# A change to a kernel

A Trainium2 kernel in raw Bass. Each change is traced through the code before it is run; then its result is given, and at the end why.

## The inputs

From the reference program:

~~~python
D_MODEL = 1024
BATCH = 1
SEQ = 512
DEPTH = 2
GRID_W = 64
CTX_LEN = 256
D_MIX = D_MODEL
BRANCH_W = D_MIX // 2
A_HEADS = 8
A_QK = BRANCH_W // (2 * A_HEADS)
A_V = 2 * A_QK
CONV_W = 3
C_HEADS = 8
C_HEAD_DIM = BRANCH_W // C_HEADS
NA_KH = 8
NA_KW = 16
D_GROUPS = 8
D_GROUP_W = BRANCH_W // D_GROUPS
Q_BLOCK = 128
ROPE_BASE = 10000.0
EPS = 1e-6
N_EVEN = (DEPTH + 1) // 2
N_ODD = DEPTH // 2
EVEN_IN = 8 * BRANCH_W
ODD_IN = 6 * BRANCH_W
DEPTH_2 = 1
SSD_HEADS = 8
SSD_HEAD_DIM = 64
SSD_D = SSD_HEADS * SSD_HEAD_DIM
SSD_GROUPS = 2
SSD_STATE = 128
SSD_CONV = 4
SSD_CHUNK = 128
SSD_CONV_DIM = SSD_D + 2 * SSD_GROUPS * SSD_STATE
SSD_COLS = SSD_D + SSD_CONV_DIM + SSD_HEADS
RWKV_HEADS = 8
RWKV_HEAD_DIM = 64
RWKV_D = RWKV_HEADS * RWKV_HEAD_DIM
DECAY_LORA = 64
AAA_LORA = 64
GATE_LORA = 128
RWKV_COLS = 3 * RWKV_D + DECAY_LORA + AAA_LORA + GATE_LORA
RWKV_GN_EPS = 64e-5
D_MIX_2 = SSD_D + RWKV_D
D_IN = SSD_COLS + RWKV_COLS
D_FF = 2816
FFN_CONV = 3
NORM_EPS = 1e-6
def setup_inputs(seed=0):
    out = dict(first_inputs(seed))
    for name, value in second_inputs(seed + 1).items():
        if name != "x":
            out[name + "_2"] = value
    return out
def setup_inputs(seed=0):
    import zlib
    import numpy as np
    out = dict(_drawn_inputs(seed))
    spreads = {}
    factors = {'lam_a': 8.0,
     'rpb_c': 6.343,
     'ssd_conv_b_2': 3.525,
     'ssd_d_2': 3.027,
     'rwkv_w2_2': 8.0,
     'rwkv_a0_2': 4.118,
     'rwkv_k_k_2': 3.667,
     'rwkv_k_a_2': 2.803,
     'rwkv_ln_w_2': 3.634,
     'rwkv_ln_b_2': 8.0,
     'ffn_conv_b_2': 3.793}
    for name, (base, spread) in spreads.items():
        noise = np.random.default_rng([zlib.crc32(name.encode()), seed]).standard_normal(out[name].shape)
        drawn = base * np.exp(spread * noise) if base else spread * noise
        out[name] = __import__('jax').numpy.asarray(drawn.astype(out[name].dtype))
    for name, factor in factors.items():
        out[name] = (out[name] * factor).astype(out[name].dtype)
    return out
~~~

## The kernel

This version passes the check below. Parts that the changes do not touch are left out, as marked.

~~~python
from contextlib import ExitStack
import concourse.bass as bass
import numpy as np
from concourse import mybir
F32 = mybir.dt.float32
F32R = mybir.dt.float32r
ALU = mybir.AluOpType
ACT = mybir.ActivationFunctionType
AX = mybir.AxisListType
P = 128
D = 1024
KD = D // P
S = 512
L = 256
TX = S // P
TC = L // P
NT = TX + TC
ST = S + L
# ... lines 19 to 26 left out
C_HEADS = 8
C_HD = 64
GRID_W = 64
ROWS = S // GRID_W
NA_KW = 16
BIAS_SLOTS = 2 * ROWS - 2
# ... lines 33 to 40 left out
    def __init__(self, eng, sem, base=0):
        self.eng, self.sem, self.base, self.n = eng, sem, base, 0
# ... lines 43 to 49 left out
class Env:
# ... lines 51 to 54 left out
    def semaphore(self, name):
# ... lines 56 to 64 left out
def bank(env, b, width=BANK, at=0):
    return env.PS[:, b * BANK + at : b * BANK + at + width]
CW = 256
PASSES = ((0, 0), (0, 1), (1, 0))
class Ring:
    def __init__(self, env, name, source, chunks, ahead=False):
        self.env, self.nc, self.source, self.chunks = env, env.nc, source, chunks
        self.hi_done, self.lo_done = env.semaphore(name + "_hi_done"), env.semaphore(name + "_lo_done")
# ... lines 73 to 93 left out
    def prefetch_next(self, sp, source, counted=False):
# ... lines 95 to 99 left out
    def hi(self, act, i, s, freed=None):
# ... lines 101 to 103 left out
        self.nc.scalar.copy(self.env.parts[s][:, 0], self.env.raw[s][:]).then_inc(self.hi_done, 1)
    def lo(self, pool, c, s):
        pool.wait_ge(self.hi_done, c + 1)
        env = self.env
        self.nc.gpsimd.tensor_tensor(env.parts[s][:, 1], env.raw[s][:], env.parts[s][:, 0].bitcast(F32), ALU.subtract).then_inc(
            self.lo_done, 1)
# ... lines 110 to 116 left out
        env = self.env
# ... lines 118 to 126 left out
        env = self.env
# ... lines 128 to 136 left out
def stage_norm(env, name, streams, xs, tmp, ring, loads=()):
    nc = env.nc
    tiles = sum(s[1] for s in streams)
    with ExitStack() as ctx:
        sem = lambda n: env.semaphore(f"{name}_{n}")
        ss = ctx.enter_context(nc.sbuf_tensor(f"{name}_ss", [P, tiles], F32))
        squares, mean_ready, root_ready, scaled, dve_step = sem("squares"), sem("mean"), sem("root"), sem("scaled"), sem("step")
        turned, read, hi_done = sem("turned"), sem("read"), sem("hi_done")
        lo_even, lo_odd = sem("lo_even"), sem("lo_odd")
        each = [(x, t, t0 + t) for x, n, t0, _g, _s in streams for t in range(n)]
        half = each[: tiles // 2], each[tiles // 2 :]
        jobs = [(s, k) for k in range(KD) for s in streams]
# ... lines 149 to 152 left out
        with nc.Block() as block:
# ... lines 154 to 158 left out
            def _(act):
# ... lines 160 to 165 left out
                for j, ((x, n, t0, _g, _s), k) in enumerate(jobs):
                    act.wait_ge(read, j + 1)
                    nc.scalar.copy(env.tok[:, 0, k, t0 * P : (t0 + n) * P], tmp[:, j % 4, 0 : n * P]).then_inc(hi_done, 1)
            @block.gpsimd
            def _(pool):
                for s in range(2):
                    ring.lo(pool, s, s)
                for j in range(0, len(jobs), 2):
                    pool.wait_ge(hi_done, j + 1)
                    nc.gpsimd.tensor_tensor(*lo_operands(j), ALU.subtract).then_inc(lo_even, 1)
            @block.vector
            def _(dve):
# ... lines 178 to 183 left out
                nc.vector.tensor_scalar(ss[:], ss[:], 1.0 / D, EPS, ALU.mult, ALU.add).then_inc(mean_ready, 1)
# ... lines 185 to 189 left out
                def lo(j):
                    dve.wait_ge(hi_done, j + 1)
                    nc.vector.tensor_tensor(*lo_operands(j), ALU.subtract).then_inc(lo_odd, 1)
                for j, ((x, n, t0, gain, shift), k) in enumerate(jobs):
                    dve.wait_ge(turned, j + 1)
                    if j >= 4:
                        dve.wait_ge(lo_odd if j % 2 else lo_even, (j - 4) // 2 + 1)
# ... lines 197 to 214 left out
def stage_out(env, name, streams, mix, source, Y, following):
    nc = env.nc
    jobs = [(x, t, t0 + t, gate) for x, n, t0, gate in streams for t in range(n)]
# ... lines 218 to 221 left out
    with ExitStack() as ctx:
        sem = lambda n: env.semaphore(f"{name}_{n}")
        sb = lambda n, shape: ctx.enter_context(nc.sbuf_tensor(f"{name}_{n}", shape, F32))
        ss, total, junk = sb("ss", [P, tiles, NC]), sb("total", [P, tiles, 1]), sb("junk", [P, CW])
        hi_done, lo_done, product, read, squared = sem("mix_hi"), sem("mix_lo"), sem("product"), sem("read"), sem("squared")
        mean_ready, root_ready, step, gated = sem("mean"), sem("root"), sem("step"), sem("gated")
        ring = Ring(env, name, source, NC)
        with nc.Block() as block:
# ... lines 230 to 241 left out
            def _(act):
                ring.hi(act, 0, 0)
                for k in range(KD):
                    nc.scalar.copy(env.tok[:, 0, k, :], mix[k]).then_inc(hi_done, 1)
                    if k == 3:
                        ring.hi(act, 0, 1)
                for n, (c, t) in enumerate(units):
# ... lines 249 to 257 left out
            def _(pe):
# ... lines 259 to 265 left out
                for n, (c, t) in enumerate(units):
# ... lines 267 to 274 left out
            def _(dve):
                st = Steps(dve, step)
                for k in range(KD):
                    dve.wait_ge(hi_done, k + 1)
                    nc.vector.tensor_tensor(env.tok[:, 1, k, :], mix[k], env.tok[:, 0, k, :].bitcast(F32), ALU.subtract).then_inc(lo_done, 1)
                for n, (c, t) in enumerate(units):
# ... lines 281 to 283 left out
                st.link(nc.vector.tensor_reduce(total[:], ss[:], AX.X, ALU.add))
                nc.vector.tensor_scalar(total[:, :, 0], total[:, :, 0], 1.0 / D, EPS, ALU.mult, ALU.add).then_inc(mean_ready, 1)
# ... lines 286 to 288 left out
                for x, t, at, _g in jobs:
# ... lines 290 to 292 left out
MOD_FIRST, MOD_LATE, MW = 8, 16, CW // 4
def mod_product(env, b, cond, slot):
    for k in range(KD):
        for j in range(4):
            m = env.nc.tensor.matmul(
                env.PS[32 * j : 32 * (j + 1), b * BANK : b * BANK + MW], cond[:, k, :], slot[:, k, j * MW : (j + 1) * MW],
                start=k == 0, stop=k == KD - 1)
    return m
def mod_columns(env, b, mod_row, chunks):
    halves = env.ident[:].rearrange("p (k x) -> p k x", x=2 * 32)
    for i, n in enumerate(chunks):
        for h in range(2):
            out = env.PS[h * MW : (h + 1) * MW, b * BANK + 4 * i : b * BANK + 4 * (i + 1)].rearrange("p (k r) -> p k r", r=2)
            m = env.nc.tensor.matmul(out, mod_row[:, n * MW : (n + 1) * MW], halves[:, :, 32 * h : 32 * h + 2], start=True, stop=True)
    return m
def mod_rows(env, b, mod_row, first, r):
    for i in range(2):
        out = bank(env, b + i).rearrange("p (c j x) -> p c j x", c=2, j=4)
        rows = mod_row[:, (first + 2 * i) * MW : (first + 2 * i + 2) * MW].rearrange("p (c x) -> p c x", x=MW)
# ... lines 312 to 315 left out
def stage_even_front(env, name, ring, pT, vN, tok_at):
    nc, A = env.nc, env.A
    COPIED, MULTIPLIED = EVEN_CHUNKS
    SLOTS = 4
    TILES = 2 * (COPIED + MULTIPLIED)
    with ExitStack() as ctx:
        sem = lambda n: env.semaphore("front_" + n)
        sb = lambda n, shape: ctx.enter_context(nc.sbuf_tensor("front_" + n, shape, F32))
        cond, npre = sb("cond", [P, KD, 32]), sb("npre", [P, 2, KD, 2])
        lam, lam_t, lam_s, ss = sb("lam", [P, 4, A_QK]), sb("lam_t", [P, A_QK]), sb("lam_s", [P, 2]), sb("ss", [P, NT])
        slots = [nc.alloc_sbuf_tensor_at(f"front_w{s}", [P, KD, CW], F32, offset=tok_at + s * KD * CW * 4) for s in range(SLOTS)]
# ... lines 327 to 347 stand in the diff
        jobs = [(s, k) for k in range(KD) for s in streams]
        x_bank, c_bank = lambda n: bank(env, n % 3), lambda n: bank(env, 3 + n % 2, L)
# ... lines 350 to 361 stand in the diff
                for n in range(SLOTS, MOD_FIRST):
# ... lines 363 to 368 stand in the diff
                    for p in (2 * c - 4, 2 * c - 3):
                        if p < MOD_LATE:
                            if p:
                                sp.wait_ge(late_ready, p)
                            sp.dma_start(late, A["w_mod"][MOD_FIRST + p]).then_inc(late_in, 16)
            @block.gpsimd
# ... lines 375 to 383 stand in the diff
            @block.tensor
            def _(pe):
                def turn(j):
                    (x, n, t0, _r), k = jobs[j]
                    if j >= 4:
                        pe.wait_ge(raw_odd if j % 2 else raw_even, (j - 4) // 2 + 1)
                    for t in range(n):
                        if k == 0:
                            pe.wait_ge(scaled, order.index(t0 + t) + 1)
                        m = nc.tensor.transpose(bank(env, 4 + j % 4, P, t * P), xs[:, t0 + t, k * P : (k + 1) * P], env.ident[:])
                    m.then_inc(turned, 1)
                pe.wait_ge(cond_ready, 1)
# ... lines 396 to 407 stand in the diff
                    if f == 0:
                        pe.wait_ge(ring.lo_done, n // 2 + 1)
                    if n >= 3:
                        pe.wait_ge(x_out, n - 2)
                    if n >= 2:
                        pe.wait_ge(c_out, n - 1)
                    out, tokens = (x_bank(n), c_bank(n)), ((0, S), (S, ST))
                    if n == 0:
                        pe.wait_ge(affine, 2)
# ... lines 417 to 424 stand in the diff
                                        o, env.parts[0][:, wp, k, 0:P], env.tok[:, tp, k, a:b], start=k == 0 and i == 0, stop=k == KD - 1 and i == 2)
                        m.then_inc(tile_ready, 1)
                    else:
                        ring.transposed(s, f, out, tokens).then_inc(tile_ready, 1)
                    if n < MOD_LATE:
# ... lines 430 to 432 left out
                        mod_product(env, 5 + n % 2, cond, late).then_inc(late_ready, 1)
                    if n == MOD_LATE:
                        pe.wait_ge(late_added, MOD_LATE)
                        mod_columns(env, 7, mod_row, range(12, 20)).then_inc(late_cols, 1)
                    if n in (MOD_LATE, MOD_LATE + 2, MOD_LATE + 4):
# ... lines 438 to 440 left out
                        mod_rows(env, 5, mod_row, (8, 8, 20)[g], (0, 1, 0)[g]).then_inc(rows_ready, 1)
                for n, (s, t) in enumerate(vjobs):
# ... lines 443 to 445 left out
                        pe.wait_ge(x_out, TILES + n - 2)
                    else:
                        pe.wait_ge(v_out, n - 2)
# ... lines 449 to 464 stand in the diff
                nc.scalar.activation(lam_s[:], lam_s[:], ACT.Exp).then_inc(lam_exp, 1)
                act.wait_ge(x_in, 16)
                act.wait_ge(c_in, 16)
                for x, t, at in (each[i] for i in order[::2]):
                    nc.scalar.activation(xs[:, at, :], x[:, t, :], ACT.Square, accum_out=ss[:, at : at + 1]).then_inc(squares, 1)
                act.wait_ge(mean_ready, 1)
                nc.scalar.activation(ss[:], ss[:], ACT.Sqrt).then_inc(root_ready, 1)
                ring.hi(act, 0, 0)
# ... lines 473 to 481 stand in the diff
                    nc.scalar.copy(pT[:, n, S:ST], c_bank(n)).then_inc(c_out, 1)
                    if n % 2:
                        c = n // 2 + 2
# ... lines 485 to 493 left out
            def _(dve):
                st = Steps(dve, step)
                def added(n, b):
                    return nc.vector.tensor_tensor(
                        mod_row[:, n * MW : (n + 1) * MW], bank(env, b, MW), bmod[:, n * MW : (n + 1) * MW], ALU.add)
                def affines(l, b, done):
# ... lines 500 to 505 stand in the diff
                        lam_t[:], lam[:, 2 * j, :], lam[:, 2 * j + 1, :], 1.0, 0.0, ALU.mult, ALU.add, lam_s[:, j : j + 1]
                    ).then_inc(lam_dot, 1)
                    dve.wait_ge(lam_dot, j + 1)
                dve.wait_ge(lam_exp, 1)
# ... lines 510 to 517 stand in the diff
                    st.inc(nc.vector.tensor_tensor_reduce(
                        xs[:, at, :], x[:, t, :], x[:, t, :], 1.0, 0.0, ALU.mult, ALU.add, ss[:, at : at + 1]))
                dve.wait_ge(step, st.n)
                dve.wait_ge(squares, NT // 2)
                nc.vector.tensor_scalar(ss[:], ss[:], 1.0 / D, EPS, ALU.mult, ALU.add).then_inc(mean_ready, 1)
                dve.wait_ge(root_ready, 1)
# ... lines 524 to 534 stand in the diff
                affines(0, 0, affine)
# ... lines 536 to 549 stand in the diff
                        nc.vector.tensor_copy(pT[:, n, 0:S], x_bank(n)).then_inc(x_out, 1)
                    else:
                        tile = E_Z * FT + n - 2 * COPIED
                        if n == 2 * COPIED:
                            dve.wait_ge(gate_done, 1)
                        nc.vector.tensor_tensor(pT[:, tile, 0:S], x_bank(n), pT[:, tile, 0:S], ALU.mult).then_inc(x_out, 1)
                        nc.vector.tensor_tensor(pT[:, tile, S:ST], c_bank(n), pT[:, tile, S:ST], ALU.mult).then_inc(c_out, 1)
                    if n < MOD_LATE:
                        dve.wait_ge(late_ready, n + 1)
                        added(MOD_FIRST + n, 5 + n % 2).then_inc(late_added, 1)
                    if n == MOD_LATE:
                        dve.wait_ge(late_cols, 1)
# ... lines 562 to 567 stand in the diff
                    if n == 0:
                        dve.wait_ge(rows_read, 3)
                    dve.wait_ge(v_ready, n + 1)
                    nc.vector.tensor_copy(vN[:, t, s * CW : (s + 1) * CW], bank(env, (TILES + n) % 3, CW)).then_inc(v_out, 1)
def stage_rope(env, pT, qk, taps):
    nc, A = env.nc, env.A
    with ExitStack() as ctx:
        sem = lambda name: env.semaphore("rc_" + name)
        sb = lambda name, shape: ctx.enter_context(nc.sbuf_tensor("rc_" + name, shape, F32))
# ... lines 577 to 580 left out
        roped, hi_done, lo_done = sem("roped"), sem("hi_done"), sem("lo_done")
        with nc.Block() as block:
# ... lines 583 to 588 left out
            def _(act):
                for n in range(2 * FT):
                    act.wait_ge(roped, n + 1)
                    nc.scalar.copy(qk[:, 0, n, :], pT[:, n, :]).then_inc(hi_done, 1)
# ... lines 593 to 600 left out
            def _(pool):
                for n in range(2 * FT):
                    pool.wait_ge(hi_done, n + 1)
                    nc.gpsimd.tensor_tensor(qk[:, 1, n, :], pT[:, n, :], qk[:, 0, n, :].bitcast(F32), ALU.subtract).then_inc(lo_done, 1)
            @block.vector
            def _(dve):
                st = Steps(dve, dve_step)
                dve.wait_ge(tables_in, 48)
                st.link(nc.vector.tensor_scalar(pT[:, 0:FT, S:ST], pT[:, 0:FT, S:ST], A_QK**-0.5, None, ALU.mult))
# ... lines 610 to 619 left out
def stage_diff_attention(env, pT, qk, vN, taps, O):
# ... lines 621 to 623 left out
    UNITS = GROUP * NT
    with ExitStack() as ctx:
        sem = lambda name: env.semaphore("da_" + name)
        sb = lambda name, shape: ctx.enter_context(nc.sbuf_tensor("da_" + name, shape, F32))
        stack = [ctx.enter_context(nc.sbuf_tensor(f"da_stack{h}", [P, 2, 2, ST], F32R)) for h in range(2)]
# ... lines 629 to 638 left out
        def unit(u):
            hh, qt = u // NT, u % NT
            return hh, qt, (ST if qt < TX else L), (list(range(NT)) if qt < TX else list(range(TX, NT)))
        with nc.Block() as block:
            @block.gpsimd
            def _(pool):
# ... lines 645 to 652 left out
                with pool.Fori(0, GROUPS) as i:
                    for r in range(GROUP):
                        pool.wait_ge(scores_ready[1], UNITS * i + NT * (r + 1))
                        load(r, i)
            @block.tensor
            def _(pe):
                for m in range(2):
                    pe.sem_inc(scores_ready[m], 2 * NT)
# ... lines 661 to 702 left out
            def _(act):
                for f in range(FT):
                    nc.scalar.activation(y[:, f, :], pT[:, E_Z * FT + f, :], ACT.Copy, scale=taps[:, f, 1:2]).then_inc(based, 1)
# ... lines 706 to 709 left out
                with act.Fori(0, GROUPS) as i:
                    n0 = UNITS * i
                    def exps(u):
                        _, _, n, _ = unit(u)
                        act.wait_ge(combined, n0 + u + 1)
                        for m in range(2):
                            act.wait_ge(max_ready[m], n0 + u + 1)
                            nc.scalar.activation(
                                ex[u % 2][m][:, 0:n], env.PS[:, 2 * m * BANK : 2 * m * BANK + n], ACT.Exp,
                                bias=neg_max[:, m : m + 1], accum_out=sums[:, u % 2, m : m + 1]).then_inc(exp_done[m], 1)
                    def copy_out(u):
# ... lines 721 to 723 left out
                        nc.scalar.copy(atT[u % 2][:, 0:n], env.PS[:, T0 : T0 + n]).then_inc(turned_out, 1)
                    def out(u):
                        hh, qt, _, _ = unit(u)
                        act.wait_ge(pv_ready, n0 + u + 3)
                        nc.scalar.activation(
                            O[:, qt, bass.ds((i * GROUP + hh) * A_V, A_V)],
                            env.PS[:, O0 + (u % 2) * BANK : O0 + (u % 2) * BANK + A_V],
                            ACT.Copy, scale=recip[:, u % 8, 0:1]).then_inc(o_out, 1)
# ... lines 732 to 739 left out
            def _(dve):
# ... lines 741 to 756 left out
                with dve.Fori(0, GROUPS) as i:
                    n0 = UNITS * i
                    st = Steps(dve, dve_step, conv_steps + 2 * UNITS * i)
                    def maximum(u, m):
                        _, _, n, _ = unit(u)
                        dve.wait_ge(scores_ready[m], n0 + u + 1 + 2 * NT)
# ... lines 763 to 791 left out
def stage_diff_post(env, pT, O):
    nc = env.nc
    G = NT * A_HEADS
    with ExitStack() as ctx:
        sem = lambda name: env.semaphore("dp_" + name)
        sb = lambda name, shape: ctx.enter_context(nc.sbuf_tensor("dp_" + name, shape, F32))
# ... lines 798 to 800 left out
        step, mean_ready, root_ready, normed, turned, mixed = (
            sem("step"), sem("mean"), sem("root"), sem("normed"), sem("turned"), sem("mixed"))
        with nc.Block() as block:
# ... lines 804 to 807 left out
            def _(dve):
# ... lines 809 to 815 left out
                nc.vector.tensor_tensor(heads, heads, ss[:].unsqueeze(2).to_broadcast([P, G, A_V]), ALU.mult).then_inc(normed, 1)
# ... lines 817 to 827 left out
            def _(pe):
                pe.wait_ge(normed, 1)
# ... lines 830 to 834 left out
def layer_even(env, gain, shift):
    nc, A = env.nc, env.A
    with ExitStack() as layer:
        sb = lambda scope, name, shape: scope.enter_context(nc.sbuf_tensor("even_" + name, shape, F32))
        pT, vN = sb(layer, "pT", [P, 5 * FT, ST]), sb(layer, "v", [P, NT, BW])
        flat = pT[:].rearrange("p n t -> p (n t)")
# ... lines 841 to 859 left out
def stage_odd_proj(env, ring, pT, kT, vN, uN):
    nc = env.nc
    ONLY_X, KEYS = ODD_CHUNKS
    with ExitStack() as ctx:
        sem = lambda name: env.semaphore("odd_" + name)
        tile_ready, x_out, c_out, n_ready, n_out = sem("tile_ready"), sem("x_out"), sem("c_out"), sem("natural_ready"), sem("natural_out")
        x_bank, c_bank = lambda j: bank(env, j % 4), lambda j: bank(env, 4 + j, L)
        jobs = [(ONLY_X + KEYS + s, vN, t) for s in range(2) for t in range(NT)]
        jobs += [(ONLY_X + KEYS + 2 + s, uN, t) for s in range(2) for t in range(TX)]
        with nc.Block() as block:
# ... lines 870 to 903 left out
            def _(act):
# ... lines 905 to 907 left out
                for j in range(2 * KEYS):
                    act.wait_ge(tile_ready, 2 * ONLY_X + j + 1)
                    nc.scalar.copy(kT[:, j, S:ST], c_bank(j)).then_inc(c_out, 1)
# ... lines 911 to 925 left out
def stage_fourier(env, pT, kT, uN, q_parts, k_parts):
    nc, A = env.nc, env.A
    with ExitStack() as ctx:
        sem = lambda name: env.semaphore("ff_" + name)
        sb = lambda name, shape: ctx.enter_context(nc.sbuf_tensor("ff_" + name, shape, F32))
# ... lines 931 to 934 left out
        hi_done, lo_done = sem("hi_done"), sem("lo_done")
        splits = [(q_parts, pT[:, f, :], f) for f in range(FT)] + [(k_parts, kT[:, f, :], f) for f in range(FT)]
        with nc.Block() as block:
# ... lines 938 to 942 left out
            def _(act):
                act.wait_ge(scaled, 1)
                for parts, x, f in splits:
                    nc.scalar.copy(parts[:, 0, f, :], x).then_inc(hi_done, 1)
                for j in range(1, 2 * FT, 2):
                    act.wait_ge(token_ready, j + 1)
                    nc.scalar.copy(mid[:, j // 2, j % 2, :], bank(env, j % 4)).then_inc(token_out, 1)
# ... lines 950 to 954 left out
            def _(pool):
                for n, (parts, x, f) in enumerate(splits):
                    pool.wait_ge(hi_done, n + 1)
                    nc.gpsimd.tensor_tensor(parts[:, 1, f, :], x, parts[:, 0, f, :].bitcast(F32), ALU.subtract).then_inc(lo_done, 1)
# ... lines 959 to 984 left out
def stage_neighbourhood(env, kT, vN, q_parts, k_parts, O):
    nc, A = env.nc, env.A
# ... lines 987 to 990 left out
    with ExitStack() as ctx:
        sem = lambda name: env.semaphore("na_" + name)
        sb = lambda name, shape: ctx.enter_context(nc.sbuf_tensor("na_" + name, shape, F32))
        bias = sb("bias", [P, C_HEADS, BIAS_SLOTS * GRID_W])
# ... lines 995 to 999 left out
        bias_in, more_bias_in = sem("bias_in"), sem("more_bias_in")
# ... lines 1001 to 1004 left out
        with nc.Block() as block:
            @block.sync
            def _(sp):
                for pairs, arrived in ((slice(0, GROUP), bias_in), (slice(GROUP, C_HEADS), more_bias_in)):
                    sp.dma_start(bias[:, pairs], A["na_bias"][:, pairs]).then_inc(arrived, 16)
# ... lines 1010 to 1064 left out
            def _(act):
                act.sem_inc(exp_done, 2)
                act.sem_inc(turned_out, 1)
                with act.Fori(0, GROUPS) as i:
# ... lines 1069 to 1076 left out
                    def copy_out(u):
                        act.wait_ge(turned, n0 + u + 3)
                        act.wait_ge(pv_ready, n0 + u + 1)
                        nc.scalar.copy(exT[u % 2][:], env.PS[:, T0 : T0 + ST]).then_inc(turned_out, 1)
# ... lines 1081 to 1086 left out
            def _(dve):
                dve.sem_inc(o_out, 2)
                dve.wait_ge(bias_in, 16)
                with dve.Fori(0, GROUPS) as i:
# ... lines 1091 to 1102 left out
                    def maximum(u, written):
                        dve.wait_ge(dve_step, st.base + written)
                        nc.vector.tensor_reduce(neg_max[:, u % 2 : u % 2 + 1], top[:, u % 2, :], AX.X, ALU.max, negate=True).then_inc(max_ready, 1)
# ... lines 1106 to 1137 left out
        sem = lambda name: env.semaphore("np_" + name)
# ... lines 1139 to 1151 left out
def layer_odd(env, gain, shift):
    nc, A = env.nc, env.A
    with ExitStack() as layer:
        sb = lambda name, shape: layer.enter_context(nc.sbuf_tensor("odd_" + name, shape, F32))
# ... lines 1156 to 1173 left out
T_XS, T_B, T_C, T_R, T_K, T_V, T_LO, T_GL = 0, 4, 6, 8, 12, 16, 20, 21
# ... lines 1175 to 1177 left out
    nc, A = env.nc, env.A
# ... lines 1179 to 1181 left out
        sem = lambda name: env.semaphore("sec_" + name)
# ... lines 1183 to 1262 left out
def stage_ssd_prep(env, pT, dtN, V):
    nc, C2 = env.nc, env.C2
    with ExitStack() as ctx:
        sem = lambda name: env.semaphore("ssp_" + name)
        sb = lambda name, shape: ctx.enter_context(nc.sbuf_tensor("ssp_" + name, shape, F32))
# ... lines 1268 to 1345 left out
def stage_ssd(env, V, zN, mix):
    nc, C2 = env.nc, env.C2
    with ExitStack() as ctx:
        sem = lambda name: env.semaphore("ssd_" + name)
        sb = lambda name, shape: ctx.enter_context(nc.sbuf_tensor("ssd_" + name, shape, F32))
# ... lines 1351 to 1355 left out
        diag_ready, scores_ready, new_ready, y_read, state_ready, step, mean_ready, turned, normed = (
            sem("diag"), sem("scores"), sem("new"), sem("y_read"), sem("state"), sem("step"), sem("mean"), sem("turned"),
            sem("normed"))
        squared, junk = sem("squared"), sq[:, BW : 2 * BW].rearrange("p (g c) -> p g c", g=2)
        units = [(t, g) for t in range(TX) for g in range(2)]
        with nc.Block() as block:
# ... lines 1362 to 1432 left out
            def _(dve):
# ... lines 1434 to 1473 left out
                flat = y[:].rearrange("p t c -> p (t c)")
# ... lines 1475 to 1488 left out
        sem = lambda name: env.semaphore("rws_" + name)
# ... lines 1490 to 1529 left out
def stage_rwkv_features(env, pT, W, G, quarter):
    nc, C2 = env.nc, env.C2
    with ExitStack() as ctx:
        sem = lambda name: env.semaphore("rwf_" + name)
# ... lines 1534 to 1549 left out
        with nc.Block() as block:
            @block.scalar
            def _(act):
                lo, gl = pT[:, T_LO, :], pT[:, T_GL, :]
# ... lines 1554 to 1672 left out
def stage_rwkv_core(env, pT, W, G, y):
    nc, C2 = env.nc, env.C2
    PAIRS = 2 * TX
    with ExitStack() as ctx:
        sem = lambda name: env.semaphore("rwc_" + name)
# ... lines 1678 to 1684 left out
        flat = lambda s: pT[:, s : s + 2, :].rearrange("p n t -> p (n t)")
# ... lines 1686 to 1700 left out
        with nc.Block() as block:
# ... lines 1702 to 1831 left out
            def _(act):
                for lv in range(1, LEVELS):
                    for b in range(2):
# ... lines 1835 to 1837 left out
                        nc.scalar.copy(pairs(t1(b)), by_head(4 * b)).then_inc(t1_out[b], 1)
                def solved(t):
                    act.wait_ge(w_ready, t + 1)
                    for m in range(2):
                        nc.scalar.copy(w_parts[m][:, t, :].rearrange("p (f h l) -> p f h l", h=2, l=HD), by_pair(0, m)).then_inc(w_out, 1)
                def valued(t):
                    act.wait_ge(n_ready, t + 1)
                    nc.scalar.copy(tokens(0, t), by_chunk(6, 0)).then_inc(n_out, 1)
                    out = y[:, :, t * P : (t + 1) * P].rearrange("p f (c l) -> p f c l", l=HD)
                    nc.scalar.copy(out, by_chunk(6, 1)).then_inc(n_out, 1)
# ... lines 1848 to 1906 left out
def stage_rwkv_post(env, pT, W, G, y):
    nc, C2 = env.nc, env.C2
    old = env.retired()
    with ExitStack() as ctx:
        sem = lambda name: env.semaphore("rwp_" + name)
        var = ctx.enter_context(nc.sbuf_tensor("rwp_var", [P, P], F32))
        mean_ready, centred, squared, sums_ready, var_ready, root_ready, inverse_ready, spread_ready, normed, shifted = (
            sem("mean"), sem("centred"), sem("squared"), sem("sums"), sem("var"), sem("root"), sem("inverse"), sem("spread"), sem("normed"), sem("shifted"))
        sq = G[:, G_RB]
        with nc.Block() as block:
# ... lines 1917 to 1932 left out
            def _(dve):
                for f in range(FT):
                    dve.wait_ge(mean_ready, f + 1)
                    nc.vector.tensor_tensor(y[:, f, :], y[:, f, :], bank(env, f), ALU.subtract).then_inc(centred, 1)
# ... lines 1937 to 1942 left out
                for f in range(FT):
                    nc.vector.scalar_tensor_tensor(
                        by_tile(y[:, f, :]), by_tile(y[:, f, :]), C2["ln_w"][:, f : f + 1], spread_view(env, 4, f), ALU.mult, ALU.mult).then_inc(normed, 1)
                for f in range(FT):
                    dve.wait_ge(normed, f + 1)
# ... lines 1948 to 1964 left out
def stage_ffn_up(env, ring, down_ring, fT, yb, taps, conv_b):
    nc, A = env.nc, env.A
    with ExitStack() as ctx:
        sem = lambda name: env.semaphore("ffu_" + name)
        ready, based, conv_done, gated, product_done, hi_done, lo_done, step = (
# ... lines 1970 to 1973 left out
        with nc.Block() as block:
# ... lines 1975 to 1994 left out
            def _(act):
                def pair(n, s, i, more):
# ... lines 1997 to 2002 left out
                    for half in range(2):
                        tap = taps[:, half, col(n), 2:3].rearrange("p a b -> p (a b)")
                        nc.scalar.activation(
                            yb[:, s, half, :], bank(env, 2 * s + half), ACT.Identity, bias=conv_b[:, half, col(n)], scale=tap).then_inc(based, 1)
# ... lines 2007 to 2009 left out
                    nc.scalar.copy(f_part(0, n), yb[:, s, 0, :]).then_inc(hi_done, 1)
# ... lines 2011 to 2016 left out
            def _(dve):
                dve.sem_inc(conv_done, 2)
                dve.sem_inc(lo_done, 2)
                with dve.Fori(0, LOOPS) as i:
                    st = Steps(dve, step, 4 * i)
                    for s in range(2):
# ... lines 2023 to 2037 left out
                        dve.wait_ge(hi_done, n + 1)
                        nc.vector.tensor_tensor(f_part(1, n), yb[:, s, 0, :], f_part(0, n).bitcast(F32), ALU.subtract).then_inc(lo_done, 1)
def stage_ffn_down(env, ring, fT, gate, Y):
    nc, A = env.nc, env.A
    with ExitStack() as ctx:
        sem = lambda name: env.semaphore("ffd_" + name)
# ... lines 2044 to 2049 left out
        with nc.Block() as block:
# ... lines 2051 to 2085 left out
            def _(dve):
                st = Steps(dve, step)
                for t in range(TX):
                    s = ss[:, t : t + 1]
                    dve.wait_ge(squared, t + 1)
                    nc.vector.tensor_scalar(s, s, 1.0 / D, EPS, ALU.mult, ALU.add).then_inc(mean_ready, 1)
# ... lines 2092 to 2094 left out
                    nc.vector.tensor_tensor(env.X[:, t, :], env.X[:, t, :], Y[:, t % 2, :], ALU.add).then_inc(updated, 1)
# ... lines 2096 to 2103 left out
def layer_second(env):
    nc, A = env.nc, env.A
    pre = lambda k: env.pre2[:, k : k + 1]
    with ExitStack() as block2:
        sb2 = lambda name, shape: block2.enter_context(nc.sbuf_tensor("b2_" + name, shape, F32))
        gates, env.pre2, pre_ffn = sb2("gates", [P, 2, D]), sb2("pre_mix", [P, KD]), sb2("pre_ffn", [P, KD])
        taps, conv_b = sb2("ffn_taps", [P, 2, FF_T, 3]), sb2("ffn_conv_b", [P, 2, FF_T])
        with ExitStack() as mixers:
            sb = lambda name, shape: mixers.enter_context(nc.sbuf_tensor("mix_" + name, shape, F32))
            env.C2 = {n: sb(n, s) for n, s in SHAPES2.items()}
            env.consts_in = env.semaphore("b2_consts_in")
            small_in = block2.enter_context(nc.semaphore("b2_small_in"))
            with nc.Block() as block:
                @block.scalar
                def _(act):
                    act.dma_start(env.pre2[:], A["pre_mix"]).then_inc(small_in, 16)
                    act.wait_ge(small_in, 16)
            pT, mix = sb("pT", [P, 22, S]), sb("mix", [P, KD, S])
            flat = pT[:].rearrange("p n t -> p (n t)")
# ... lines 2123 to 2165 left out
def build_program(nc, A, out):
    env = Env()
    env.nc, env.A = nc, A
    env.stage_semaphores = []
    with ExitStack() as ctx:
        sb = lambda name, shape: ctx.enter_context(nc.sbuf_tensor(name, shape, F32))
        env.PS = ctx.enter_context(nc.psum_tensor("banks", [P, 8 * BANK], F32))
        env.X = sb("resid_x", [P, TX, D])
        env.ident = sb("identity", [P, P])
        env.gain = sb("gain", [P, 2, KD, 2])
        env.shift = sb("shift", [P, 2, KD, 2])
        env.neg_lam = sb("neg_lam", [P, 1])
        env.subln = sb("subln_col", [P, 1])
        env.raw = [sb(f"weight_chunk{s}", [P, KD, CW]) for s in range(2)]
        env.raw_in = [ctx.enter_context(nc.semaphore(f"weight_chunk_in{s}")) for s in range(2)]
        env.raw_count = [0, 0]
        env.even_stacked = [ctx.enter_context(nc.semaphore(f"even_stacked{s}")) for s in range(2)]
        env.odd_stacked = [ctx.enter_context(nc.semaphore(f"odd_stacked{s}")) for s in range(2)]
        gain = lambda l, r: lambda k: env.gain[:, l, k, r : r + 1]
        shift = lambda l, r: lambda k: env.shift[:, l, k, r : r + 1]
        with ExitStack() as first:
            env.CX = first.enter_context(nc.sbuf_tensor("resid_ctx", [P, TC, D], F32))
            env.gate = first.enter_context(nc.sbuf_tensor("gate", [P, 3, D], F32))
# ... lines 2189 to 2192 left out
        with nc.Block() as block:
            @block.sync
            def _(sp):
                sp.dma_start(out.rearrange("b (t p) d -> p (b t) d", p=P), env.X[:]).then_inc(stored, 16)
# ... lines 2197 to 2200 left out
def columns(v, tile=P):
    return np.ascontiguousarray(v.reshape(-1, tile).T)
# ... lines 2203 to 2216 left out
def dft_constants():
# ... lines 2218 to 2221 left out
    scale = 1.0 / np.sqrt(S * C_HD)
    token = np.stack([np.cos(at), np.sin(at)]).reshape(2, TX, P, S).transpose(2, 0, 1, 3)
    pair = np.eye(P // C_HD)
    feature = np.stack([np.kron(pair, np.cos(af)), -np.kron(pair, np.sin(af))]) * scale
    return np.ascontiguousarray(token, np.float32), np.ascontiguousarray(feature.transpose(1, 0, 2), np.float32)
def window_bias(rpb):
# ... lines 2228 to 2234 left out
    return np.ascontiguousarray(both.reshape(P, C_HEADS, BIAS_SLOTS * GRID_W))
def second_constants():
# ... lines 2237 to 2247 left out
    return {k: np.ascontiguousarray(v, np.float32) for k, v in c.items()}
def second_arrays(I):
# ... lines 2250 to 2257 left out
    a["c2_ssd_taps"] = I["ssd_conv_w_2"][0].reshape(4, 8, P).transpose(2, 1, 0)
# ... lines 2259 to 2264 left out
    a["c2_r_k"] = np.where(same[:, None], I["rwkv_r_k_2"][0].reshape(FT, P).T[:, :, None], np.float32(0))
# ... lines 2266 to 2271 left out
    up = I["ffn_w_up_2"][0].reshape(D, 2, FF_T, P).transpose(0, 2, 1, 3).reshape(D, 2 * D_FF)
    a["ffn_up"] = chunked(up)
    a["ffn_taps"] = I["ffn_conv_w_2"][0].reshape(3, 2, FF_T, P).transpose(3, 1, 2, 0)
    a["ffn_conv_b"] = I["ffn_conv_b_2"][0].reshape(2, FF_T, P).transpose(2, 0, 1)
    a["ffn_down"] = I["ffn_w_down_2"][0].reshape(FF_T // 2, 2, P, D).transpose(0, 2, 1, 3)
    return a
def host_arrays(I):
    a = {}
    a["x"], a["ctx"] = I["x"][0], I["ctx"][0]
    cond = np.zeros((P, KD, 32), np.float32)
    cond[:, :, 0:2] = np.stack([I["c"][0], I["c_ctx"]], -1).reshape(KD, P, 2).transpose(1, 0, 2)
    a["cond"] = cond
# ... lines 2284 to 2290 stand in the diff
    a["ident"] = np.eye(P, dtype=np.float32)
    a["subln"] = np.ascontiguousarray(np.tile(I["subln_a"][0], 2)[:, None])
    halves = lambda branches: [2 * b + h for b in branches for h in range(BW // CW)]
    w = I["w_in_even"][0].copy()
    maps = w[:, 0 : 2 * BW].reshape(D, 2, A_HEADS * A_QK // P, P // A_QK, 2, A_QK)
    w[:, 0 : 2 * BW] = maps.transpose(0, 1, 4, 2, 3, 5).reshape(D, 2 * BW)
    a["w_in_even"] = chunked(w)[halves([0, 1, 3, 6, 7, 5, 4, 2])]
    a["rope"], a["rope_swap"] = rope_constants()
    a["conv_b"] = np.ascontiguousarray(I["conv_b"][0].reshape(3, FT, P).transpose(2, 1, 0))
# ... lines 2300 to 2305 left out
def kernel(**inputs):
# ... lines 2307 to 2309 left out
    arrays = {"in_" + k: np.ascontiguousarray(v) for k, v in host_arrays(inputs).items()}
    nc = bacc.Bacc("TRN2", target_bir_lowering=False, num_devices=1)
    A = {k[3:]: nc.dram_tensor(k, v.shape, mybir.dt.from_np(v.dtype), kind="ExternalInput").ap() for k, v in arrays.items()}
    out = nc.dram_tensor("out", (1, S, D), F32, kind="ExternalOutput").ap()
# ... lines 2314 to 2316 left out
~~~

## The check

Each version is built for the chip and then run in the instruction-level simulator with its race detector on. The run must end, and the outputs must be finite and agree with the reference within bounds. A version can fail by a data race, a semaphore race, a deadlock, NaN or inf, wrong values, a read of memory that it has not written, or a refusal by the build. The simulator fills memory that was never written with NaN and refuses most reads of bytes that still belong to an earlier tile.

## Change 1, to the kernel above

~~~diff
--- before.py
+++ after.py
@@ -327,21 +327,23 @@
         flat = pT[:].rearrange("p n t -> p (n t)")
         xs = flat[:, 0 : NT * D].rearrange("p (t d) -> p t d", d=D)
         turned_x = flat[:, NT * D : 2 * NT * D].rearrange("p (k t) -> p k t", t=ST)
+        xs_turned = flat[:, 0 : NT * D].rearrange("p (k t) -> p k t", t=ST)
         late = flat[:, 2 * NT * D : 2 * NT * D + KD * CW].rearrange("p (k n) -> p k n", n=CW)
         v_flat = vN[:].rearrange("p t c -> p (t c)")
         mod_row, bmod = v_flat[:, 0 : 24 * MW], v_flat[:, 24 * MW : 48 * MW]
+        gates_in, bias_in, cleared = sem("gates_in"), sem("bias_in"), sem("cleared")
         cond_in, cond_ready, small_in, x_in, c_in = sem("cond_in"), sem("cond_ready"), sem("small_in"), sem("x_in"), sem("c_in")
         w_in = [sem(f"w_mod_in{s}") for s in range(SLOTS)]
         mod_ready, mod_added, cols_ready, affine = sem("mod_ready"), sem("mod_added"), sem("cols_ready"), sem("affine")
         lam_dot, lam_exp, step = sem("lam_dot"), sem("lam_exp"), sem("step")
         squares, mean_ready, root_ready, scaled, turned, raw_even, raw_odd = (
             sem("squares"), sem("mean"), sem("root"), sem("scaled"), sem("turned"), sem("raw_even"), sem("raw_odd"))
-        normed, hi_done, lo_even, lo_odd = sem("normed"), sem("hi_done"), sem("lo_even"), sem("lo_odd")
+        normed, hi_done, lo_pool, lo_dve = sem("normed"), sem("hi_done"), sem("lo_pool"), sem("lo_dve")
         late_in, late_ready, late_added, late_cols, late_affine, rows_ready, rows_read = (
             sem("late_in"), sem("late_ready"), sem("late_added"), sem("late_cols"), sem("late_affine"), sem("rows_ready"), sem("rows_read"))
         tile_ready, x_out, c_out, gate_done, v_ready, v_out = (
             sem("tile_ready"), sem("x_out"), sem("c_out"), sem("gate_done"), sem("v_ready"), sem("v_out"))
-        SMALL = 16 * 8
+        SMALL = 16 * 4
         streams = [(env.X, TX, 0, 0), (env.CX, TC, TX, 1)]
         each = [(x, t, t0 + t) for x, n, t0, _r in streams for t in range(n)]
         order = (0, 4, 1, 5, 2, 3)
@@ -350,12 +352,17 @@
         vjobs = [(s, t) for s in range(2) for t in range(NT)]
         job_cols = lambda j: slice(jobs[j][0][2] * P, (jobs[j][0][2] + jobs[j][0][1]) * P)
         job_raw = lambda j: turned_x[:, jobs[j][1], job_cols(j)]
+        job_norm = lambda j: xs_turned[:, jobs[j][1], job_cols(j)]
+        on_pool = lambda j: (j // 2 + j % 2) % 2 == 0
         job_part = lambda j, part: env.tok[:, part, jobs[j][1], job_cols(j)]
         with nc.Block() as block:
             @block.sync
             def _(sp):
                 def weights(c):
                     sp.dma_start(env.raw[c % 2][:], A["w_in_even"][c]).then_inc(env.raw_in[c % 2], 16)
+                sp.dma_start(cond[:], A["cond"]).then_inc(cond_in, 16)
+                sp.dma_start(env.X[:], A["x"].rearrange("(t p) d -> p t d", p=P)).then_inc(x_in, 16)
+                sp.dma_start(env.CX[:], A["ctx"].rearrange("(t p) d -> p t d", p=P)).then_inc(c_in, 16)
                 for s in range(SLOTS):
                     sp.dma_start(slots[s][:], A["w_mod"][s]).then_inc(w_in[s], 16)
                 weights(0)
@@ -363,6 +370,8 @@
                     sp.wait_ge(mod_ready, n - SLOTS + 1)
                     sp.dma_start(slots[n % SLOTS][:], A["w_mod"][n]).then_inc(w_in[n % SLOTS], 16)
                 weights(1)
+                for n, l in enumerate((0, 0, 1)):
+                    sp.dma_start(env.gate[:, n, :], A["norm_post"][l].partition_broadcast(P)).then_inc(gates_in, 16)
                 for c in range(2, ring.chunks):
                     sp.wait_ge(ring.lo_done, c - 1)
                     weights(c)
@@ -375,9 +384,10 @@
             def _(pool):
                 def lo(j):
                     pool.wait_ge(hi_done, j + 1)
-                    nc.gpsimd.tensor_tensor(job_part(j, 1), job_raw(j), job_part(j, 0).bitcast(F32), ALU.subtract).then_inc(lo_even, 1)
+                    pool.wait_ge(normed, j + 1)
+                    nc.gpsimd.tensor_tensor(job_part(j, 1), job_norm(j), job_part(j, 0).bitcast(F32), ALU.subtract).then_inc(lo_pool, 1)
                 ring.lo(pool, 0, 0)
-                for j in range(0, len(jobs), 2):
+                for j in filter(on_pool, range(len(jobs))):
                     lo(j)
                 for c in range(1, ring.chunks):
                     ring.lo(pool, c, c % 2)
@@ -396,12 +406,12 @@
                 for n in range(MOD_FIRST):
                     pe.wait_ge(w_in[n % SLOTS], 16 * (n // SLOTS + 1))
                     if n >= SLOTS:
-                        pe.wait_ge(mod_added, n - SLOTS + 2)
+                        pe.wait_ge(mod_added, n - SLOTS + 1)
                     mod_product(env, n % SLOTS, cond, slots[n % SLOTS]).then_inc(mod_ready, 1)
-                    if n >= SLOTS:
-                        for j in range(4 * (n - SLOTS), 4 * (n - SLOTS) + 4):
+                    if n < SLOTS:
+                        for j in range(4 * n, 4 * n + 4):
                             turn(j)
-                pe.wait_ge(mod_added, MOD_FIRST + 1)
+                pe.wait_ge(mod_added, MOD_FIRST)
                 mod_columns(env, 0, mod_row, range(MOD_FIRST)).then_inc(cols_ready, 1)
                 for n in range(TILES):
                     s, f = n // 2 % 2, n % 2
@@ -417,8 +427,8 @@
                         pe.wait_ge(raw_odd, KD)
                         pe.wait_ge(raw_even, KD)
                         for k in range(KD):
-                            pe.wait_ge(lo_even, k + 1)
-                            pe.wait_ge(lo_odd, k + 1)
+                            pe.wait_ge(lo_pool, k + 1)
+                            pe.wait_ge(lo_dve, k + 1)
                             for i, (wp, tp) in enumerate(PASSES):
                                 for o, (a, b) in zip(out, tokens):
                                     m = nc.tensor.matmul(
@@ -449,16 +459,13 @@
                     ring.natural(s, t, bank(env, (TILES + n) % 3, CW)).then_inc(v_ready, 1)
             @block.scalar
             def _(act):
-                act.dma_start(cond[:], A["cond"]).then_inc(cond_in, 16)
-                act.dma_start(env.X[:], A["x"].rearrange("(t p) d -> p t d", p=P)).then_inc(x_in, 16)
-                act.dma_start(env.CX[:], A["ctx"].rearrange("(t p) d -> p t d", p=P)).then_inc(c_in, 16)
                 act.dma_start(env.ident[:], A["ident"]).then_inc(small_in, 16)
-                act.dma_start(bmod, A["b_mod"]).then_inc(small_in, 16)
                 act.dma_start(npre[:], A["norm_pre"]).then_inc(small_in, 16)
                 act.dma_start(lam[:], A["lam_a"].partition_broadcast(P)).then_inc(small_in, 16)
                 act.dma_start(env.subln[:], A["subln"]).then_inc(small_in, 16)
-                for n, l in enumerate((0, 0, 1)):
-                    act.dma_start(env.gate[:, n, :], A["norm_post"][l].partition_broadcast(P)).then_inc(small_in, 16)
+                act.wait_ge(cleared, 1)
+                for j in range(4):
+                    act.dma_start(bmod[32 * j : 32 * j + 2], A["b_mod"][j]).then_inc(bias_in, 16)
                 act.wait_ge(cond_in, 16)
                 nc.scalar.activation(cond[:], cond[:], ACT.Silu).then_inc(cond_ready, 1)
                 act.wait_ge(lam_dot, 2)
@@ -473,9 +480,12 @@
                 for j in range(0, len(jobs), 2):
                     act.wait_ge(turned, j + 1)
                     nc.scalar.copy(job_raw(j), bank(env, 4 + j % 4, jobs[j][0][1] * P)).then_inc(raw_even, 1)
+                act.wait_ge(affine, 2)
                 for j in range(len(jobs)):
-                    act.wait_ge(normed, j + 1)
-                    nc.scalar.copy(job_part(j, 0), job_raw(j)).then_inc(hi_done, 1)
+                    act.wait_ge(raw_odd if j % 2 else raw_even, j // 2 + 1)
+                    (_x, _n, _t, r), k = jobs[j]
+                    nc.scalar.activation(
+                        job_part(j, 0), job_raw(j), ACT.Identity, bias=env.shift[:, 0, k, r : r + 1], scale=env.gain[:, 0, k, r : r + 1]).then_inc(hi_done, 1)
                 ring.hi(act, 0, 1)
                 for n in range(2 * COPIED):
                     act.wait_ge(tile_ready, n + 1)
@@ -500,6 +510,8 @@
                     cols = bank(env, b, 4 * MOD_FIRST).rearrange("p (j k r) -> p j k r", j=2, k=KD)
                     nc.vector.scalar_tensor_tensor(env.gain[:, l], cols[:, 1], 1.0, npre[:, l], ALU.add, ALU.mult).then_inc(done, 1)
                     nc.vector.tensor_copy(env.shift[:, l], cols[:, 0]).then_inc(done, 1)
+                nc.vector.memset(v_flat, 0.0).then_inc(cleared, 1)
+                dve.wait_ge(cleared, 1)
                 dve.wait_ge(small_in, SMALL)
                 for j in range(2):
                     nc.vector.tensor_tensor_reduce(
@@ -510,8 +522,6 @@
                 st.link(nc.vector.tensor_tensor(env.neg_lam[:], lam_s[:, 1:2], lam_s[:, 0:1], ALU.subtract))
                 st.link(nc.vector.tensor_scalar(env.neg_lam[:], env.neg_lam[:], -LAM_INIT0, None, ALU.add))
                 st.link(nc.vector.tensor_scalar(env.subln[:], env.subln[:], 1.0 - LAM_INIT0, None, ALU.mult))
-                nc.vector.memset(mod_row, 0.0).then_inc(mod_added, 1)
-                dve.wait_ge(mod_added, 1)
                 dve.wait_ge(x_in, 16)
                 dve.wait_ge(c_in, 16)
                 for x, t, at in (each[i] for i in order[1::2]):
@@ -524,11 +534,12 @@
                 st.link(nc.vector.reciprocal(ss[:], ss[:]))
                 for x, t, at in (each[i] for i in order):
                     nc.vector.tensor_scalar(xs[:, at, :], x[:, t, :], ss[:, at : at + 1], None, ALU.mult).then_inc(scaled, 1)
+                dve.wait_ge(bias_in, 16 * 4)
                 for n in range(MOD_FIRST):
                     dve.wait_ge(mod_ready, n + 1)
                     added(n, n % SLOTS).then_inc(mod_added, 1)
-                    if n >= SLOTS:
-                        for j in (4 * (n - SLOTS) + 1, 4 * (n - SLOTS) + 3):
+                    if n < SLOTS:
+                        for j in (4 * n + 1, 4 * n + 3):
                             dve.wait_ge(turned, j + 1)
                             nc.vector.tensor_copy(job_raw(j), bank(env, 4 + j % 4, jobs[j][0][1] * P)).then_inc(raw_odd, 1)
                 dve.wait_ge(cols_ready, 1)
@@ -536,14 +547,17 @@
                 dve.wait_ge(affine, 2)
                 def lo(j):
                     dve.wait_ge(hi_done, j + 1)
-                    nc.vector.tensor_tensor(job_part(j, 1), job_raw(j), job_part(j, 0).bitcast(F32), ALU.subtract).then_inc(lo_odd, 1)
+                    dve.wait_ge(normed, j + 1)
+                    nc.vector.tensor_tensor(job_part(j, 1), job_norm(j), job_part(j, 0).bitcast(F32), ALU.subtract).then_inc(lo_dve, 1)
                 for j, ((_x, n, t0, r), k) in enumerate(jobs):
                     dve.wait_ge(raw_odd if j % 2 else raw_even, j // 2 + 1)
                     nc.vector.tensor_scalar(
-                        job_raw(j), job_raw(j), env.gain[:, 0, k, r : r + 1], env.shift[:, 0, k, r : r + 1], ALU.mult, ALU.add).then_inc(normed, 1)
-                    if j % 2 and j >= 2:
+                        job_norm(j), job_raw(j), env.gain[:, 0, k, r : r + 1], env.shift[:, 0, k, r : r + 1], ALU.mult, ALU.add).then_inc(normed, 1)
+                    if j >= 2 and not on_pool(j - 2):
                         lo(j - 2)
-                lo(len(jobs) - 1)
+                for j in (len(jobs) - 2, len(jobs) - 1):
+                    if not on_pool(j):
+                        lo(j)
                 for n in range(TILES):
                     dve.wait_ge(tile_ready, n + 1)
                     if n < 2 * COPIED:
@@ -562,6 +576,7 @@
                         affines(1, 7, late_affine)
                     if n in (MOD_LATE, MOD_LATE + 2, MOD_LATE + 4):
                         g = (n - MOD_LATE) // 2
+                        dve.wait_ge(gates_in, 16 * 3)
                         dve.wait_ge(rows_ready, g + 1)
                         nc.vector.tensor_tensor(env.gate[:, g, :], env.PS[:, 5 * BANK : 7 * BANK], env.gate[:, g, :], ALU.mult).then_inc(rows_read, 1)
                 for n, (s, t) in enumerate(vjobs):
@@ -2284,7 +2299,7 @@
     a["w_mod"] = np.concatenate([chunked(I["w_mod"][l]) for l in range(2)])
     b_mod = np.zeros((4, 32, 24, MW), np.float32)
     b_mod[:, 0:2] = I["b_mod"].reshape(24, 4, MW).transpose(1, 0, 2)[:, None]
-    a["b_mod"] = b_mod.reshape(P, 24 * MW)
+    a["b_mod"] = np.ascontiguousarray(b_mod[:, 0:2].reshape(4, 2, 24 * MW))
     a["norm_pre"] = np.ascontiguousarray(np.broadcast_to(I["norm_pre"].reshape(2, KD, P).transpose(2, 0, 1)[..., None], (P, 2, KD, 2)))
     a["norm_post"] = I["norm_post"]
     a["lam_a"] = I["lam_a"][0]
~~~

### Trace

1. Hunks in order.
- Names: `xs_turned` is a second view of flat 0..6144; adds `gates_in`, `bias_in`, `cleared`; renames lo_even/lo_odd to lo_pool/lo_dve; SMALL becomes 64.
- Helpers: `job_norm`, `on_pool`.
- Sync: takes the cond, X and CX loads at the front, and three gate loads after `weights(1)`.
- Pool: reads `job_norm`, waits `normed`, takes the `on_pool` jobs.
- PE: mod_added counts drop by one; turns move to n < 4; tile 0 waits use the new names.
- ACT: loses those loads; loads bmod in four 2-row pieces after `cleared`; computes hi as an Identity activation.
- DVE: memset of all `v_flat` first; old memset gone; `bias_in` wait; odd copies move to n < 4; norm writes `job_norm`; lo split changes; `gates_in` wait.
- Host: b_mod becomes (4, 2, 1536).

2. Small-load count. ACT issues ident, npre, lam and subln on `small_in`: 4 × 16 = 64 = SMALL. All four precede `act.wait_ge(cleared, 1)`, so DVE's wait is met whatever the memset does. `cond_in`, `x_in` and `c_in` each still receive one 16.

3. The bias. vN is 6 × 512 = 3072 columns; mod_row is 24 × 64 = 1536 and bmod the next 1536, so the memset covers both exactly. The DMAs write partitions 0–1, 32–33, 64–65 and 96–97, each [2, 1536] from `A["b_mod"][j]`. Could a DMA land before the zeros? ACT waits `cleared` before issuing. Could `added` read a half-landed bias? `dve.wait_ge(bias_in, 16 * 4)` demands the full sum of four transfers, and the Trainium skill's DMA page says the full increment means the data has landed; only the sum of all four is used, so shared counting is harmless. Rows such as 2–31 hold zeros as the old host array did. DVE's own memset is fenced by `dve.wait_ge(cleared, 1)`, which replaces the removed mod_added fence.

4. mod_added counts. The memset increment is gone, so added(n) brings it to n+1. For n=4 PE reuses bank 0 and waits 1, meaning added(0) ended; n=7 waits 4, meaning added(3). mod_columns waits 8, meaning added(0) to added(7), the eight chunks of mod_row that it reads. Counts agree.

5. Turns and start-up cycle. PE n=0: product 0 into bank 0, then turns 0..3 into banks 4..7, waiting `scaled`. That needs DVE past small_in, lam_exp, mean and root, and ACT past cleared, cond_in, lam_dot. DVE's memset has no preceding wait, so ACT proceeds. Could DVE stall PE? At n=0 DVE waits mod_ready 1 (bias_in already independent of PE), then turned 2 and 4, copying jobs 1 and 3. PE n=1 turn 4 waits raw_even 1 (ACT job 0), turn 5 raw_odd 1, turn 7 raw_odd 2: jobs 1 and 3, done at DVE n=0. Last, turn 15 waits raw_odd 6, job 11, copied at DVE n=2. ACT's even loop follows `ring.hi(act, 0, 0)`, whose weights come after four slot loads on sync, none blocked. Sync's n=4 waits mod_ready 1. No cycle. Products use banks 0–3 and turns 4–7, so no bank is shared between a turn and a product.

6. xs_turned overlays xs, which the PE transposes read. May DVE write `job_norm(0)` (flat 0..511) while a transpose still reads xs? The norm loop is preceded by `dve.wait_ge(cols_ready, 1)`, raised by mod_columns' matmul, issued after turn 15. The Trainium skill's TensorE page says matmuls, of which a transpose is a mode, complete in program order, so all reads are over. ACT's Square outputs in xs ended before `squares`; DVE's scaled writes are covered through `scaled` 6 and then cols_ready. No overlap with turned_x (6144..12287) or late (12288..14335).

7. hi on ACT. It reads job_raw, gain and shift. `act.wait_ge(affine, 2)` covers both DVE writes, layer 0. Odd job j waits raw_odd j//2+1, even waits raw_even: job 7 waits raw_odd 4, jobs 1,3,5,7. Since DVE no longer writes job_raw in place, there is no read/write conflict. Output goes to tok, overlaid on the w_mod slots; affine 2 follows cols_ready, which follows all eight products, so the slots are finished with. Scale and bias are [128,1] operands, a legal ACTIVATE form per the Trainium skill. The destination is the same part the old copy wrote.
Numerics: ACT applies one fused rounding, DVE two; lo = norm − hi, so hi + lo still reconstructs norm up to the lo rounding. This is harmless.

8. lo split. on_pool(j): j=0 yes, 1 no, 2 no, 3 yes, 4 yes, 5 no; 14 no (7), 15 yes (8). Each pair 2k, 2k+1 has exactly one per engine, in ascending order, so `lo_pool` k+1 and `lo_dve` k+1 cover both streams of k; totals 8 and 8. DVE does lo(j-2) inside the loop, the last being 13, then 14 from the tail; 15 is skipped there and Pool runs it. Nothing missed or doubled. Both engines wait hi_done and normed j+1; ACT's hi depends on neither lo nor normed, so no deadlock. GpSimd's operands are all SBUF.

9. Overwrites of pT. Tiles 0..7 sit on xs_turned, 8..15 on turned_x. DVE's first pT write waits tile_ready 1, which PE raises after lo_pool 8 and lo_dve 8, and each lo followed its hi. Thus every read of job_norm and job_raw has ended. ACT's c_out copies wait tile_ready too. vN writes still wait rows_read 3.

10. Gates. env.gate is filled by three sync loads; DVE waits gates_in 48 before the first multiply. These loads sit after weights(1), and no wait between them and the c=2 loop can be blocked by them. The only printed in-stage reader is that multiply. SMALL no longer covers it, but the new wait does.

11. Tile 0 banks: x_bank 0 was read by affines (affine 2 waited), c_bank 3 was last read by added(7) (mod_added 8 waited). Bank 4 and later late products on 5 and 6 follow the raw_odd and raw_even 8 waits. Closed.

12. Weighing: no fault survived. The riskiest access is DVE's write of job_norm over xs; it is closed by `dve.wait_ge(cols_ready, 1)` with PE's completion order. Next is the piecewise bias, closed by `cleared` and `bias_in` 64. Some ring and late wait lines are left out, but none carries a changed name's count in what is printed. The forecast is a pass.

Verdict before the run: it passes the check (chance of passing: 90 in 100).

### Result

The version passed the check. It also gave the right result on a Trainium2 chip.

## Why change 1 passed

A near version failed with a data race:

~~~text
RaceCondition: Single-core race (core 0)
READ(even_pT) without proper synchronization with prior op WRITE(even_pT) which is Activation instruction #22, but this READ is only synchronized with Activation instructions through #21.
Prior Instruction I-2899 : ACT TensorCopy wait:S[front_turned]>=13 out=[dt.float32@even_pT_set+10752:[[15360, 128], [1, 512]]] in=[dt.float32@banks_set+2048:[[4096, 128], [1, 512]]]  update:S[front_raw_even]++1
[cut]
~~~

From that version to this one:

~~~diff
--- before.py
+++ after.py
@@ -483,5 +483,5 @@
                 act.wait_ge(affine, 2)
                 for j in range(len(jobs)):
-                    act.wait_ge(raw_odd, j // 2 + 1)
+                    act.wait_ge(raw_odd if j % 2 else raw_even, j // 2 + 1)
                     (_x, _n, _t, r), k = jobs[j]
                     nc.scalar.activation(
~~~

The easiest break is ACT reading its own earlier writes. The even-job copies write `job_raw(j)` on ACT, and the new Identity activation reads them on the same engine. The removed `act.wait_ge(normed, j + 1)` had ordered this through DVE. The line that keeps it now is `act.wait_ge(raw_odd if j % 2 else raw_even, j // 2 + 1)`.

The near version waited on `raw_odd` for every job. Its message names the write: wait `front_turned` >= 13 is job 12, bank 4 (offset 2048), even_pT offset 6144 + 6 × 768 = 10752. It does not name the reader, likely the job-12 activation.

`affine` 2 already covers the earlier even copies: `cols_ready` follows turn 14, which waits `raw_even` (14 − 4)//2 + 1 = 6, so jobs 0 to 10 are ordered. That fits "only ... through #21". Jobs 12 and 14 are left, and `raw_even` 7 and 8 cover them.

The rule, that program order on ACT does not order a read after a write, comes from the message. The Trainium skill's VectorE page supports it, reporting a stale ScalarE accumulator output used as the next operation's scale. The near version on a chip: not run.

The trace in hindsight. Step 7 decided it: even jobs wait `raw_even`, odd jobs `raw_odd`, each to j//2 + 1. It did not say that for even jobs the writer is ACT itself, nor that `affine` leaves only jobs 12 and 14 uncovered, so the line's full need went unstated. The pass supports steps 5, 6 and 8 on deadlock, the overlay of `xs_turned` on `xs`, and the lo split. Step 12 admits left-out ring and late waits; the verdict did not turn on them.

To carry over. When an engine comes to read directly what it wrote itself, and a wait that passed through another engine is dropped, list each write and check that some semaphore covers it, the last ones above all, since earlier ones may be covered by an unrelated chain.
